# A change to a kernel

A Trainium2 kernel in raw Bass. Each change is traced through the code before it is run; then its result is given, and at the end why.

## The inputs

From the reference program:

~~~python
D_MODEL = 1024
BATCH = 1
SEQ = 256
DEPTH = 2
N_EVEN = (DEPTH + 1) // 2
N_ODD = DEPTH // 2
EPS = 1e-6
GM_GROUPS = 4
GM_CH = D_MODEL // 8
GM_WIDTH = GM_GROUPS * GM_CH
GM_CHUNK = 128
POOL_WINDOWS = (2, 4, 8, 16)
POOL_GROUPS = len(POOL_WINDOWS)
POOL_CH = D_MODEL // 8
POOL_WIDTH = POOL_GROUPS * POOL_CH
POOL_MAXW = max(POOL_WINDOWS)
EVEN_IN = 2 * GM_WIDTH + POOL_WIDTH
EVEN_MIX = GM_WIDTH + POOL_WIDTH
DA_HEADS = D_MODEL // 128
DA_QK_DIM = 64
DA_V_DIM = 2 * DA_QK_DIM
DA_Q_WIDTH = DA_HEADS * 2 * DA_QK_DIM
DA_V_WIDTH = DA_HEADS * DA_V_DIM
ODD_IN = 2 * DA_Q_WIDTH + DA_V_WIDTH
Q_BLOCK = 128
ROPE_THETA = 10000.0
PEER_HEADS = 8
PEER_NKEYS = 128
PEER_EXPERTS = PEER_NKEYS * PEER_NKEYS
PEER_QDIM = 256
PEER_HALF = PEER_QDIM // 2
PEER_TOPK = 16
PEER_TOKEN_BLOCK = 128
DEPTH_2 = 1
N_MEM = 256
D_MIX = D_MODEL
HEAD_DIM = 64
RET_WIDTH = D_MIX // 2
RWKV_WIDTH = D_MIX - RET_WIDTH
RET_HEADS = RET_WIDTH // HEAD_DIM
RWKV_HEADS = RWKV_WIDTH // HEAD_DIM
def setup_inputs(seed=0):
    out = dict(first_inputs(seed))
    for name, value in second_inputs(seed + 1).items():
        if name != "x":
            out[name + "_2"] = value
    return out
def setup_inputs(seed=0):
    import zlib
    import numpy as np
    out = dict(_drawn_inputs(seed))
    spreads = {}
    factors = {'norm_mix': 3.981,
     'norm_ffn': 3.41,
     'ev_g_v': 8.0,
     'ev_b_s': 7.454,
     'ev_pool_scale': 6.049,
     'od_lam_q1': 8.0,
     'od_g_sub': 7.06,
     'ret_gn_w_2': 2.876,
     'ret_gn_b_2': 7.042,
     'rwkv_w_up_2': 8.0,
     'rwkv_a0_2': 3.865,
     'rwkv_a_up_2': 3.745,
     'rwkv_k_k_2': 3.352,
     'rwkv_k_a_2': 2.755,
     'rwkv_gn_w_2': 3.26,
     'rwkv_gn_b_2': 7.379,
     'norm_xattn_2': 8.0,
     'norm_mem_2': 7.089,
     'norm_mlp_2': 5.928}
    for name, (base, spread) in spreads.items():
        noise = np.random.default_rng([zlib.crc32(name.encode()), seed]).standard_normal(out[name].shape)
        drawn = base * np.exp(spread * noise) if base else spread * noise
        out[name] = __import__('jax').numpy.asarray(drawn.astype(out[name].dtype))
    for name, factor in factors.items():
        out[name] = (out[name] * factor).astype(out[name].dtype)
    return out
~~~

## The kernel

This version passes the check below. Parts that the changes do not touch are left out, as marked.

~~~python
import math
import numpy as np
import concourse.bass as bass
from concourse import mybir
F32 = mybir.dt.float32
F32R = mybir.dt.float32r
I32 = mybir.dt.int32
U32 = mybir.dt.uint32
ALU = mybir.AluOpType
ACT = mybir.ActivationFunctionType
AX_X = mybir.AxisListType.X
P = 128
D = 1024
KB = D // P
T = 256
TT = T // P
BANK = 512
RING = 4
HEADS, TOPK, KEYS = 8, 16, 128
# ... lines 20 to 29 left out
def shape_constants():
# ... lines 31 to 61 left out
    attn_mask = np.concatenate([diag, np.zeros((P, P), np.float32), diag], axis=1)
# ... lines 63 to 75 left out
    before = (s < t) & chunk_same
# ... lines 77 to 87 left out
        self.sem = nc.alloc_semaphore(name)
# ... lines 89 to 93 left out
class Chain:
    def __init__(self, signal, engine):
        self.steps, self.engine, self.n = signal, engine, 0
    def __call__(self, instruction):
        self.n += 1
        instruction.then_inc(self.steps.sem, 1)
        self.engine.wait_ge(self.steps.sem, self.steps.at(self.n))
# ... lines 101 to 125 left out
class Core:
    def __init__(self, nc, dram):
# ... lines 128 to 151 left out
        self.work = sb("work", [P, 512])
        self.squares = sb("squares", [P, 2, T])
        self.kept = sb("kept", [P, 16 * T])
        self.kv = view(self.kept, 0, 16, T)
        self.later = view(self.kept, 0, 2, D)
# ... lines 157 to 162 stand in the diff
        self.mod = sb("mod", [P, 2, 48])
        self.gain = sb("gain", [P, 4, KB])
        self.trig = sb("trig", [P, 4, T])
        self.pick = Picks(sb, self.kept[:, 3 * D + RING * P:4 * D].rearrange("p (t a b) -> p t a b", t=TT, a=TOPK))
# ... lines 167 to 171 left out
    def sig(self, name):
        if name not in self.flags:
            self.flags[name] = Signal(self.nc, name)
        return self.flags[name]
# ... lines 176 to 178 left out
    def col(self, name, n=None):
        a, b = COLS[name]
        return self.cols[:, a:b] if n is None else self.cols[:, a + n:a + n + 1]
    def keep_warm(self, count, bank=7):
        for _ in range(count):
            self.nc.tensor.matmul(self.bank[bank][:], self.c("zeros"), self.const[:, 0:BANK], start=True, stop=True)
# ... lines 185 to 252 left out
    def sum_squares(self, pe):
# ... lines 254 to 256 left out
        self.nc.tensor.matmul(sums, self.c("ones"), self.work[:, T:2 * T], start=True, stop=False)
# ... lines 258 to 261 left out
    def take_root(self, act, root):
        summed, logged = self.sig("square_sums"), self.sig("root_logged")
        act.wait_ge(summed.sem, summed.at(1))
        self.nc.scalar.activation(root, self.bank[4][:, 0:T], ACT.Ln, bias=self.c("eps"), scale=1.0 / D).then_inc(logged.sem, 1)
        act.wait_ge(logged.sem, logged.at(1))
        return self.nc.scalar.activation(root, root, ACT.Exp, scale=-0.5)
# ... lines 268 to 270 left out
    def square_apart(self, act, parts, src, n, ready=None):
        squared = self.sig("squared")
        if ready is not None:
# ... lines 274 to 304 left out
    def product(self, out, slot, rhs, k, start, stop):
        high, low = self.high[:, slot, k * P:(k + 1) * P], self.low[:, slot, k * P:(k + 1) * P]
        skip = not (start or stop)
        mm = None
# ... lines 309 to 315 stand in the diff
        multiplied, rounded, lowered = sig("norm_scaled"), sig("norm_rounded"), sig("norm_lowered")
        seg, k = self.take_segment()
        following = self.segments[k + 1] if (squares is not None or aside_act is not None) and k + 1 < len(self.segments) else None
        blocks = seg.count // groups
        per_turn = RING * groups
        scaled = view(self.arena, 0, KB, T)
        with nc.Block() as block:
            @block.sync
            def _(sp):
                for dst, name in loads:
                    sp.dma_start(dst, self.dram[name]).then_inc(loaded.sem, 16)
                self.stream(sp, seg, k)
                if loads:
                    sp.wait_ge(loaded.sem, loaded.at(16 * len(loads)))
            @block.tensor
            def _(pe):
                def begin(turn, b, g):
                    slot = (b * groups + g) % RING
                    if g == 0:
                        pe.wait_ge(free.sem, turn * RING + free.at(b + 1 - RING))
                    pe.wait_ge(sig(f"low{slot}_ready").sem,
                               turn * groups + ((b * groups + g) // RING + seg.first // RING + 1))
                    return slot
                def part(b, g, slot, c):
                    x = (rhs_high[:, g * KB + c, :], rhs_low[:, g * KB + c, :])
                    mm = self.product(self.bank[b][:, 0:T], slot, x, c, g + c == 0, g == groups - 1 and c == KB - 1)
                    if c == KB - 1:
                        mm.then_inc(used.sem, 1)
                def tiles(turn, only=range(RING)):
                    for b in only:
                        for g in range(groups):
# ... lines 347 to 349 left out
                if norm is None:
                    with pe.Fori(0, blocks // RING) as turn:
                        tiles(turn)
                else:
# ... lines 354 to 363 left out
                    if blocks > RING:
                        with pe.Fori(1, blocks // RING) as turn:
                            tiles(turn)
                if squares is not None:
                    self.sum_squares(pe)
                    self.keep_warm(ROOT_IDLE)
            def take_out(eng):
                def finish(i, t):
                    b = t // groups
                    eng.wait_ge(used.sem, i * per_turn + (seg.first + RING + t + 1))
                    take(i * RING + b, self.bank[b][:, 0:T]).then_inc(free.sem, 1)
# ... lines 375 to 380 left out
            written_out = norm is not None or squares is not None or aside is not None
            @block.scalar
            def _(act):
                finish, make = take_out(act) if engine == "scalar" else nothing, make_high(act)
                if not written_out:
                    self.paced(act, seg, per_turn, RING - 1, make, finish, groups, prepared=True)
                    return
                if squares is not None:
                    self.prepare_root()
                if norm is not None:
                    shift = norm[2]
                    for c in range(KB):
                        act.wait_ge(multiplied.sem, multiplied.at(c + 1))
# ... lines 394 to 399 stand in the diff
                    if done:
                        finish(n // per_turn, n % per_turn)
                    if squares is not None and done and last:
                        self.square(act, squares, n // groups, free if squares is self.x else None)
                    if n + RING - 1 < seg.count:
                        make(n // per_turn, n % per_turn + RING - 1)
                    elif following:
                        self.make_high(act, following, 0, n + RING - 1 - seg.count)
# ... lines 408 to 413 stand in the diff
            def _(dve):
                finish, make = take_out(dve) if engine == "vector" else nothing, make_low(dve)
                if not written_out:
                    self.paced(dve, seg, per_turn, RING - 1, make, finish, groups, prepared=True)
                    return
                if norm is not None:
                    src, gain, shift, by = norm
                    def low(c):
                        dve.wait_ge(rounded.sem, rounded.at(c + 1))
                        high = self.h_high[:, c, :].bitcast(F32)
                        if shift is None:
# ... lines 425 to 429 left out
                    for c in range(KB):
                        nc.vector.scalar_tensor_tensor(out=scaled[:, c, :], in0=src[:, c, :], scalar=gain[:, c:c + 1], in1=by,
# ... lines 432 to 435 left out
                steps = iter(()) if aside is None else aside(dve)
                for n in range(seg.count):
                    done = (n + 1) % groups == 0
                    if done:
                        if squares is not None and n // groups >= 2:
                            self.add_square(dve, n // groups - 1)
# ... lines 442 to 444 left out
                    elif following:
                        self.make_low(dve, following, 0, n + RING - 1 - seg.count)
                    for _ in range(per_tile):
                        next(steps, None)
                for _ in steps:
                    pass
        if squares is not None:
            self.close_root()
        if norm is not None:
            for s in (multiplied, rounded, lowered):
                s.close(KB)
        free.close(blocks)
        loaded.close(16 * len(loads))
    def copy_to(self, dst, func=ACT.Identity, offset=0):
        return lambda n, bank: self.nc.scalar.activation(dst[:, n + offset, :], bank, func)
    def add_to_x(self, gate=None):
        def fn(n, bank):
            x = self.x[:, n, :]
            if gate is None:
                return self.nc.vector.tensor_tensor(x, bank, x, ALU.add)
            return self.nc.vector.scalar_tensor_tensor(out=x, in0=bank, scalar=gate(n), in1=x, op0=ALU.mult, op1=ALU.add)
        return fn
# ... lines 467 to 470 left out
        eng.wait_ge(loaded.sem, loaded.at(16 * len(pairs)))
        return 16 * len(pairs)
# ... lines 473 to 479 stand in the diff
    if n < EARLY_MODS:
        n = (n - FIRST_MODS) % 16
        return core.arena[:, (16 + n) * D:(17 + n) * D]
    return core.later[:, n % 2, :]
def load_modulations(core, sp, q):
    first = FIRST_MODS + 4 * q
    buffer = core.arena[:, (16 + 4 * (q % 4)) * D:(20 + 4 * (q % 4)) * D].rearrange("p (n c) -> p n c", n=4)
    tiles = core.dram["ada_first"][first:first + 4].rearrange("n p c -> p n c")
    sp.dma_start(buffer, tiles).then_inc(core.sig(f"mod_chunk{q}_loaded").sem, 16)
def modulations(core, dve, blocks):
    nc, sig = core.nc, core.sig
    step, weighed = sig("mod_step"), sig("mod_weighed")
    link = Chain(step, dve)
    mod = core.mod[:].rearrange("p l n -> p (l n)")
    def biased(first, last):
        part = mod[:, first:last]
        link(nc.vector.tensor_tensor(part, part, core.col("ada_b")[:, first:last], ALU.add))
    def gain(layer, which, name):
        scale = core.mod[:, layer, (3 * which + 1) * KB:(3 * which + 2) * KB]
        link(nc.vector.scalar_tensor_tensor(out=core.gain[:, 2 * layer + which, :], in0=scale, scalar=1.0,
                                            in1=core.col(f"{name}{layer}"), op0=ALU.add, op1=ALU.mult))
    for n in blocks:
        if n < FIRST_MODS:
            dve.wait_ge(sig(f"mod{n}_loaded").sem, 16)
        elif n < EARLY_MODS:
            dve.wait_ge(sig(f"mod_chunk{(n - FIRST_MODS) // 4}_loaded").sem, 16)
        else:
            dve.wait_ge(sig(f"mod_slot{n % 2}_loaded").sem, 16 * ((n - EARLY_MODS) // 2 + 1))
        block = modulation_block(core, n)
        i = nc.vector.scalar_tensor_tensor(out=block, in0=block, scalar=1.0, in1=core.silu[:], op0=ALU.mult, op1=ALU.mult,
# ... lines 510 to 515 stand in the diff
            biased(0, 2 * KB)
            gain(0, 0, "norm_mix")
        elif n == 3 * KB - 1:
            biased(2 * KB, 3 * KB)
# ... lines 520 to 528 stand in the diff
def load_later_modulation(core, eng, n):
    if n >= 2 * MODS:
        return
    i = n - EARLY_MODS
    if i >= 2:
        eng.wait_ge(core.sig("mod_weighed").sem, i - 1)
# ... lines 535 to 541 stand in the diff
        eng.dma_start(table[c], zeros).then_inc(cleared.sem, 16)
class MemoryProjection:
    def __init__(self, core):
        self.core = core
        self.seg, k = core.take_segment()
        self.following = core.segments[k + 1]
        self.used, self.kept = core.sig("tiles_used"), core.sig("memory_kept")
# ... lines 549 to 560 left out
    def lows(self, eng, *tiles):
        for n in tiles:
            self.low(eng, n)
            yield
    def bank(self, n):
        return self.core.bank[6 + n % 2][:, 0:T]
    def multiply(self, pe, *tiles):
        core = self.core
        for n in tiles:
            core.wait_turn(pe, self.seg, n // RING, n % RING)
            if n >= 2:
                pe.wait_ge(self.kept.sem, self.kept.at(n - 1))
# ... lines 573 to 575 left out
    def wait_kept(self, pe, n):
        pe.wait_ge(self.kept.sem, self.kept.at(n + 1))
    def keep(self, act, *tiles):
        core = self.core
        for n in tiles:
            act.wait_ge(self.used.sem, self.seg.first + RING + n + 1)
            core.nc.scalar.activation(core.kv[:, n, :], self.bank(n), ACT.Identity).then_inc(self.kept.sem, 1)
def setup(core):
    nc, sig = core.nc, core.sig
    row_loaded, cols_loaded, tables = sig("row_loaded"), sig("cols_loaded"), sig("tables_loaded")
    silu_kept = sig("silu_kept")
    with nc.Block() as block:
        @block.sync
        def _(sp):
            def load_first(n):
                sp.dma_start(modulation_block(core, n), core.dram["ada_first"][n]).then_inc(sig(f"mod{n}_loaded").sem, 16)
# ... lines 592 to 601 left out
        def _(act):
# ... lines 603 to 611 left out
            for k in range(KB):
                core.square_apart(act, view(core.scratch, 0, KB, T), core.x, k)
            core.take_root(act, core.work[:, 0:T])
# ... lines 615 to 621 stand in the diff
            core.sum_parts(pe, view(core.scratch, 0, KB, T))
            core.keep_warm(12)
        @block.vector
        def _(dve):
# ... lines 626 to 629 left out
            for n, _ in enumerate(modulations(core, dve, range(0, FIRST_MODS))):
# ... lines 631 to 634 left out
def angle_parts(core):
    A = core.arena
    return (A[:, 8192:8192 + 2 * T].bitcast(I32), view(A, 8704, 2, T), A[:, 9216:9216 + T], view(A, 9472, 4, T))
def angles(core, dve, loads):
# ... lines 639 to 641 left out
    dve.wait_ge(loaded.sem, loaded.at(16 * loads))
    link(nc.vector.tensor_copy(pos_f, pos.rearrange("p (n t) -> p n t", n=2)))
    for which, freq in enumerate(("inv_freq_a", "inv_freq_b")):
        for quarter in range(2):
            out = angle[:, 2 * which + quarter, :]
            link(nc.vector.tensor_scalar(out, pos_f[:, which, :], core.c(freq), None, ALU.mult))
            yield
            link(nc.vector.tensor_scalar(turns, out, 1.0 / (2 * math.pi), 0.25 * quarter, ALU.mult, ALU.add))
            yield
            link(nc.vector.tensor_scalar(turns, turns, ROUND, None, ALU.add))
            yield
            link(nc.vector.tensor_scalar(turns, turns, ROUND, None, ALU.subtract))
            yield
# ... lines 655 to 657 left out
            for part in (high, mid, low):
                link(nc.vector.scalar_tensor_tensor(out=out, in0=turns, scalar=-part, in1=out,
                                                    op0=ALU.mult, op1=ALU.add))
                yield
            if quarter:
                link(nc.vector.tensor_scalar(out, out, math.pi / 2, None, ALU.add))
                yield
            link(nc.vector.tensor_scalar(out, out, 3.1415925, -3.1415925, ALU.min, ALU.max))
            yield
# ... lines 667 to 672 left out
def token_major(core, jobs, aside=None):
    nc, sig = core.nc, core.sig
    turned, kept = sig("turned"), sig("turned_kept")
    groups = []
    for src, dst in jobs:
        blocks = src.shape[1]
# ... lines 679 to 681 left out
    with nc.Block() as block:
        @block.tensor
        def _(pe):
            for n, (src, dst, t, b) in enumerate(groups):
                if n >= 4:
                    pe.wait_ge(kept.sem, kept.at(n - 3))
                transposes(core, pe, [src[:, b + i, t * P:(t + 1) * P] for i in range(4)], [core.bank[n % 4]], turned)
        @block.scalar
        def _(act):
            for n, (src, dst, t, b) in enumerate(groups):
                act.wait_ge(turned.sem, turned.at(n + 1))
                nc.scalar.activation(dst[:, t, b * P:(b + 4) * P], core.bank[n % 4][:], ACT.Identity).then_inc(kept.sem, 1)
# ... lines 694 to 700 left out
def even_mixer(core):
    nc, sig, A = core.nc, core.sig, core.arena
    proj = view(A, 2048, 12, T)
# ... lines 704 to 706 left out
    centred, squares, tokens = view(A, 5120, 4, T), view(A, 6144, 4, T), view(A, 7168, 2, 4 * P)
# ... lines 708 to 710 left out
    mask, cat = A[:, 13952:14080], view(A, 14336, 8, T)
# ... lines 712 to 716 left out
    root = core.work[:, 0:T]
    with nc.Block() as block:
# ... lines 719 to 737 left out
        def _(act):
# ... lines 739 to 742 left out
            nc.scalar.activation(root, var, ACT.Sqrt, bias=core.c("eps"), scale=1.0 / 512).then_inc(rooted.sem, 1)
# ... lines 744 to 773 left out
    token_major(core, [(centred, tokens)], aside=lambda dve: modulations(core, dve, range(30, 34)))
# ... lines 775 to 806 left out
    core.linear("vector", core.add_to_x(lambda n: core.mod[:, 0, n + 2 * KB:n + 2 * KB + 1]),
                aside=lambda dve: modulations(core, dve, range(34, 40)), squares=core.x, root=core.work[:, 0:T])
def mixer_norm(core, layer):
    return core.x, core.gain[:, 2 * layer, :], core.mod[:, layer, 0:KB], core.work[:, 0:T]
# ... lines 811 to 814 left out
def peer_queries(core, layer):
    nc, sig, A = core.nc, core.sig, core.arena
    queries, keys = view(A, 0, 16, T), view(A, 4096, 16, KEYS)
    loads = [(A[:, 4096:4096 + 16 * KEYS], f"peer_keys{layer}")]
    turning = layer == 0
    if turning:
        core.linear("scalar", core.copy_to(queries), loads=loads + [(angle_parts(core)[0], "positions")],
                    aside=lambda dve: angles(core, dve, len(loads) + 1), per_tile=3, norm=ffn_norm(core, layer))
    else:
        core.linear("scalar", core.copy_to(queries), loads=loads, norm=ffn_norm(core, layer))
    scored, kept = sig("keys_scored"), sig("key_scores_kept")
    with nc.Block() as block:
        @block.tensor
        def _(pe):
            for g in range(TT * 4):
                t, first = g // 4, (g % 4) * 4
                if g >= 4:
                    pe.wait_ge(kept.sem, kept.at(g - 3))
# ... lines 833 to 838 left out
        def _(act):
            for g in range(TT * 4):
                act.wait_ge(scored.sem, scored.at(g + 1))
                nc.scalar.activation(core.arena[:, SCORES_AT + g * BANK:SCORES_AT + (g + 1) * BANK], core.bank[g % 4][:], ACT.Identity) \
                    .then_inc(kept.sem, 1)
# ... lines 844 to 856 left out
def pick_experts(core, link, scores, t, h):
# ... lines 858 to 907 left out
    yield
    for s in range(2):
        i = nc.vector.tensor_tensor(b.sums[:, s], b.sums[:, s], b.at_f[:, t, s, :].unsqueeze(1).to_broadcast([P, 16, 16]), ALU.mult)
    link(i)
    yield
# ... lines 913 to 915 left out
    yield
    if t == 0:
        link(nc.vector.scalar_tensor_tensor(out=b.expert[:], in0=chosen[:, 0], scalar=float(P), in1=chosen[:, 1],
                                            op0=ALU.mult, op1=ALU.add))
        link(nc.vector.scalar_tensor_tensor(out=b.expert[:], in0=b.expert[:], scalar=float(P),
                                            in1=core.c("token").to_broadcast([P, TOPK]), op0=ALU.mult, op1=ALU.add))
        nc.vector.tensor_copy(b.spot[:, h], b.expert[:]).then_inc(core.sig("experts_picked").sem, 1)
    elif h == HEADS - 1:
        nc.vector.tensor_copy(b.firsts[:], b.chosen[:, 0, 1]).then_inc(core.sig("experts_picked").sem, 1)
    yield
# ... lines 926 to 935 left out
def load_gates(core, sp, layer, n):
    slot = n % RING
    if n >= RING:
        weighed = core.sig("acts_weighed")
        sp.wait_ge(weighed.sem, weighed.at(n - RING + 1))
# ... lines 941 to 947 left out
def peer_scores(core, layer):
    nc, sig = core.nc, core.sig
    used, free, step, picked = sig("tiles_used"), sig("bank_free"), sig("dve_step"), sig("experts_picked")
    exped, gated, turned, cleared = sig("gates_exped"), sig("gates_ready"), sig("turned"), sig("table_cleared")
# ... lines 952 to 956 left out
    gates = lambda n: b.expo[:, 0, n, :].unsqueeze(1) if n < HEADS else b.expo[:, 1]
    exp_at = {picked_at(h) + 2: h for h in range(HEADS)} | {PICKED_BY + 2: HEADS}
    gate_at = {picked_at(h) + 4: h for h in range(HEADS)} | {GATED_BY: HEADS}
    with nc.Block() as block:
# ... lines 961 to 967 stand in the diff
        @block.tensor
        def _(pe):
            with pe.Fori(0, P // RING) as turn:
# ... lines 971 to 981 left out
        def _(act):
            for n in range(P):
# ... lines 984 to 989 left out
                    core.make_high(act, following, 0, ahead - P)
                if ahead in exp_at:
# ... lines 992 to 999 stand in the diff
            scatter_gates(core, pool, layer, range(SCATTERED_EARLY))
        @block.vector
# ... lines 1002 to 1012 stand in the diff
                    total = b.total[:, 0:1] if h < HEADS else b.total[:, HEADS:2 * HEADS]
                    of = gates(h)
# ... lines 1015 to 1017 left out
                    nc.vector.tensor_tensor(of, of, total.unsqueeze(2).to_broadcast(list(of.shape)), ALU.mult) \
                        .then_inc(gated.sem, 1)
                while done < all_steps and done * PICKED_BY < n * all_steps:
                    next(picking)
# ... lines 1022 to 1034 left out
def peer_weigh(core, layer):
    nc, sig, b = core.nc, core.sig, core.pick
# ... lines 1037 to 1040 left out
    groups, ring, size = P // 4, 4, [P, 4, P]
    scattered, gated, cleared = sig("gates_scattered"), sig("gates_ready"), sig("table_cleared")
# ... lines 1043 to 1047 left out
    with nc.Block() as block:
# ... lines 1049 to 1057 left out
        def _(pe):
            def difference(g):
# ... lines 1060 to 1065 left out
                nc.tensor.matmul(out, b.firsts[:], eye[:, at:at + 4].unsqueeze(2).to_broadcast(size), start=True, stop=False)
                nc.tensor.matmul(out, eye, minus_iota.unsqueeze(1).to_broadcast(size), start=False, stop=True).then_inc(differ.sem, 1)
# ... lines 1068 to 1129 left out
def peer_output(core, layer):
    nc, sig = core.nc, core.sig
    used, summed, rounded, split = sig("tiles_used"), sig("experts_summed"), sig("act_rounded"), sig("act_split")
    early, late, turned = sig("early_tokens_kept"), sig("late_tokens_kept"), sig("turned")
    kept = sig("x_kept")
    seg, k = core.take_segment()
    following = core.segments[k + 1]
    beside = layer == 0
# ... lines 1138 to 1141 left out
    squares = view(core.arena, 4096, KB, T)
    weighed = sig("acts_weighed")
    mem_loaded, mem_squared, mem_added, mem_summed, mem_logged = (
        sig(n) for n in ("mem_loaded", "mem_squared", "mem_added", "mem_summed", "mem_logged"))
    mem_total = core.work[:, T:2 * T]
    with nc.Block() as block:
        @block.sync
        def _(sp):
            if not beside:
# ... lines 1151 to 1160 left out
        def _(pe):
# ... lines 1162 to 1179 left out
            if not beside:
# ... lines 1181 to 1194 left out
        def _(act):
            ahead = RING - 1
            for n in range(P):
                if n >= ahead:
                    act.wait_ge(used.sem, seg.first + RING + n - ahead + 1)
# ... lines 1200 to 1207 stand in the diff
                    if m >= 2:
                        act.wait_ge(mem_added.sem, max(1, m - 2))
                    nc.scalar.activation(core.squares[:, m % 2, :], core.mem[:, m, :], ACT.Square).then_inc(mem_squared.sem, 1)
            core.prepare_root()
            if not beside:
                act.wait_ge(mem_summed.sem, 1)
                nc.scalar.activation(mem_total, core.bank[0][:, 0:T], ACT.Ln, bias=core.c("eps"), scale=1.0 / D).then_inc(mem_logged.sem, 1)
# ... lines 1215 to 1221 left out
            for d in range(KB):
                core.square_apart(act, squares, core.x, d, kept)
            core.make_high(act, following, 0, 2)
# ... lines 1225 to 1231 stand in the diff
                slot = n % RING
                dve.wait_ge(rounded.sem, rounded.at(n + 1))
                nc.vector.tensor_tensor(core.act_low[:, slot, :], acts[:, n, :], core.act_high[:, slot, :].bitcast(F32),
# ... lines 1235 to 1237 left out
                if beside and n >= 9 and n % 4 == 1:
                    next(steps, None)
                if not beside and n >= 44 and n % 8 == 4 and 1 <= n // 8 - 5 < KB:
# ... lines 1241 to 1254 left out
            for d in range(KB):
                if d % 2 == 0:
                    dve.wait_ge(turned.sem, turned.at(d // 2 + 1))
                core.add_to_x(lambda n: core.mod[:, layer, 5 * KB + n:5 * KB + n + 1])(
                    d, core.bank[d // 2][:, (d % 2) * T:(d % 2 + 1) * T]).then_inc(kept.sem, 1)
# ... lines 1260 to 1265 left out
    kept.close(KB)
    core.close_parts_root()
    for s in (rounded, split, weighed):
# ... lines 1269 to 1276 left out
def rope(core, src, dst, pairs, cos, sin, clearing=False, memory=None):
    nc, sig = core.nc, core.sig
# ... lines 1279 to 1281 left out
    cosb, sinb = (a.unsqueeze(1).to_broadcast(two) for a in (cos, sin))
    side = core.scratch[:, 0:4 * BANK].rearrange("p (b n t) -> p b n t", b=4, n=2)
    with nc.Block() as block:
        @block.tensor
        def _(pe):
# ... lines 1287 to 1291 left out
            if memory is None:
# ... lines 1293 to 1295 left out
        if memory is not None:
# ... lines 1297 to 1304 left out
            @block.scalar
            def _(act):
                clear_table(core, act, 1)
# ... lines 1308 to 1314 stand in the diff
        @block.vector
        def _(dve):
            link = Chain(step, dve)
# ... lines 1318 to 1329 left out
def block_rms(core, src, blocks, ones, count, eps, squares, root, centre=None, memory=None, tiles=(), highs=(), lows=()):
    nc, sig = core.nc, core.sig
    step, meaned, squared, summed, logged = (sig(n) for n in ("dve_step", "mean_ready", "squared", "square_sums", "logged"))
    flat = lambda a: a.rearrange("p n t -> p (n t)")
    banks = blocks // 2
    src_f, squares_f, root_f = flat(src), flat(squares), flat(root)
    with nc.Block() as block:
        @block.tensor
        def _(pe):
            if centre is not None:
# ... lines 1340 to 1346 left out
            if memory is None:
# ... lines 1348 to 1350 left out
        if memory is not None:
# ... lines 1352 to 1355 left out
        def _(act):
            core.prepare_root()
            if memory is not None:
# ... lines 1359 to 1365 left out
            if memory is not None:
                memory.keep(act, *tiles)
        @block.vector
        def _(dve):
            link = Chain(step, dve)
            for n in range(banks):
                part = slice(n * BANK, (n + 1) * BANK)
                if centre is not None:
# ... lines 1374 to 1381 left out
            if memory is not None:
                memory.low(dve, *lows)
    step.close(step.used)
    meaned.close(banks if centre is not None else 0)
    for s in (squared, summed, logged):
        s.close(banks)
def odd_mixer(core):
    nc, sig, A = core.nc, core.sig, core.arena
    proj, turned, tokens, o = view(A, 0, 24, T), view(A, 6144, 16, T), view(A, 10240, 2, 8 * P), view(A, 12288, 8, T)
    squares, root = view(A, 14336, 8, T), view(A, 16384, 8, T)
    mask = A[:, 18432:18432 + 384]
    probs = A[:, 18816:18816 + 2 * 768].rearrange("p (b m k) -> p b m k", b=2, m=2)
    combined, combined_T = view(A, 20352, 2, 384), view(A, 21120, 2, 384)
# ... lines 1395 to 1401 stand in the diff
    with nc.Block() as block:
        @block.tensor
        def _(pe):
            core.keep_warm(3)
        @block.vector
        def _(dve):
            link = Chain(step, dve)
            for i in range(2):
                link(nc.vector.tensor_tensor(product, lam[:, 2 * i], lam[:, 2 * i + 1], ALU.mult))
                link(nc.vector.tensor_reduce(minus_lam[:, i:i + 1], product, AX_X, ALU.add))
            nc.vector.tensor_scalar(gain, core.col("od_g_sub"), 1.0 - LAM_INIT, None, ALU.mult).then_inc(sig("lam_summed").sem, 1)
# ... lines 1413 to 1423 left out
    scored, peaked, exped, weighed, flipped, kept, mixed = (sig(x) for x in (
        "heads_scored", "heads_peaked", "heads_exped", "heads_weighed", "heads_flipped", "flips_kept", "heads_mixed"))
    scored_taken, mixed_taken = sig("scores_taken"), sig("mixed_taken")
    of = lambda a, h, m, i: a[:, 4 * (h % 2) + 2 * i + m:4 * (h % 2) + 2 * i + m + 1]
# ... lines 1428 to 1430 left out
    with nc.Block() as block:
        @block.tensor
        def _(pe):
# ... lines 1434 to 1444 left out
            for h in range(HEADS):
                if h + 2 < HEADS:
                    scores(h + 2)
                pe.wait_ge(weighed.sem, weighed.at(h + 1))
                if h >= 2:
                    pe.wait_ge(kept.sem, kept.at(h - 1))
# ... lines 1451 to 1455 left out
                pe.wait_ge(kept.sem, kept.at(h + 1))
# ... lines 1457 to 1464 left out
        def _(dve):
            link = Chain(step, dve)
            def peaks(h):
                dve.wait_ge(scored.sem, scored.at(h + 1))
                if h >= 2:
                    dve.wait_ge(weighed.sem, weighed.at(h - 1))
                s = probs[:, h % 2]
                for m in range(2):
                    i = nc.vector.scalar_tensor_tensor(out=s[:, m], in0=core.bank[2 * (h % 2) + m][:, 0:384], scalar=0.125,
                                                       in1=mask, op0=ALU.mult, op1=ALU.add)
# ... lines 1475 to 1481 left out
            for h in range(HEADS):
# ... lines 1483 to 1499 left out
                j.then_inc(weighed.sem, 1)
            step.used = link.n
        @block.scalar
        def _(act):
            for h in range(HEADS + 1):
# ... lines 1505 to 1515 left out
                if h < HEADS:
                    act.wait_ge(flipped.sem, flipped.at(h + 1))
                    src, dst = core.bank[4 + h % 2], combined_T[:, h % 2]
                    nc.scalar.activation(dst, src[:, 0:384], ACT.Identity).then_inc(kept.sem, 1)
    step.close(step.used)
    for s in (scored, peaked, exped, weighed, flipped, kept, mixed, scored_taken, mixed_taken):
        s.close(HEADS)
    block_rms(core, o, 8, "ones", P, core.c("eps"), squares, root)
    with nc.Block() as block:
        @block.vector
# ... lines 1526 to 1532 stand in the diff
    with nc.Block() as block:
        @block.vector
        def _(dve):
            for k in range(KB):
                nc.vector.scalar_tensor_tensor(out=core.x[:, k, :], in0=core.x[:, k, :], scalar=core.col(gain, k), in1=root,
                                               op0=ALU.mult, op1=ALU.mult).then_inc(kept.sem, 1)
        @block.scalar
        def _(act):
            core.prepare_root()
            for k in range(KB):
                core.square_apart(act, squares, core.x, k, kept)
            core.take_root(act, root)
# ... lines 1545 to 1549 left out
    kept.close(KB)
    core.close_parts_root()
def second_projection(core):
    nc, sig = core.nc, core.sig
    multiplied, rounded = sig("mem_scaled"), sig("mem_rounded")
    scaled, gain, root = view(core.arena, 14592, KB, T), core.col("norm_mem_2"), core.work[:, T:2 * T]
    def on_vector(dve):
        for c in range(KB):
            nc.vector.scalar_tensor_tensor(out=scaled[:, c, :], in0=core.mem[:, c, :], scalar=gain[:, c:c + 1], in1=root,
                                           op0=ALU.mult, op1=ALU.mult).then_inc(multiplied.sem, 1)
            yield
            yield
            dve.wait_ge(rounded.sem, rounded.at(c + 1))
            nc.vector.tensor_tensor(core.mem_low[:, c, :], scaled[:, c, :], core.mem_high[:, c, :].bitcast(F32), ALU.subtract)
            yield
    def on_scalar(act):
        for c in range(KB):
            yield
            act.wait_ge(multiplied.sem, multiplied.at(c + 1))
            nc.scalar.activation(core.mem_high[:, c, :], scaled[:, c, :], ACT.Identity).then_inc(rounded.sem, 1)
            yield
            yield
    core.linear("scalar", core.copy_to(view(core.arena, 0, 32, T)), norm=plain_norm(core, "norm_mix_2"), aside=on_vector,
                aside_act=on_scalar)
    multiplied.close(KB)
    rounded.close(KB)
def scaled_and_shifted(core, dst, src, gain, bias):
    for b in range(4):
        i = core.nc.vector.tensor_scalar(dst[:, b, :], src[:, b, :], core.col(gain, b), core.col(bias, b), ALU.mult, ALU.add)
    return i
def retention(core, memory):
    nc, sig, A = core.nc, core.sig, core.arena
    proj, turned, tokens = view(A, 0, 31, T), view(A, 10496, 8, T), view(A, 12544, 2, 4 * P)
    decay, scores = view(A, 13568, 8, 3 * P), view(A, 16640, 8, 3 * P)
    y, cat = view(A, 19712, 4, T), view(A, 20736, 8, T)
    rope(core, proj[:, 0:8], turned, 4, core.trig[:, 3, :], core.trig[:, 2, :], memory=memory)
# ... lines 1586 to 1592 left out
    later = [(A[:, 31744:31744 + 512], "rwkv_up"), (A[:, 32256:32768], "rwkv_g_up"), (core.scratch[0:32, 3584:4096], "rwkv_g_up_tail"),
             (core.scratch[:, 2048:2048 + 8 * P], "rwkv_masks")]
    n = [0]
    with nc.Block() as block:
# ... lines 1597 to 1631 left out
        def _(dve):
# ... lines 1633 to 1637 left out
            dve.wait_ge(loaded.sem, loaded.at(16 * (1 + len(later))))
# ... lines 1639 to 1658 left out
    centred, squares, root = view(A, 13568, 4, T), view(A, 14592, 4, T), view(A, 15616, 4, T)
# ... lines 1660 to 1662 left out
    with nc.Block() as block:
# ... lines 1664 to 1670 left out
        def _(act):
            nc.scalar.activation(squares, proj[:, 12:16], ACT.Silu).then_inc(gated.sem, 1)
# ... lines 1673 to 1684 left out
def rwkv(core, memory):
    nc, sig, A = core.nc, core.sig, core.arena
    proj, cat = view(A, 0, 31, T), view(A, 20736, 8, T)
# ... lines 1688 to 1694 left out
    sig_w, a, gate, kk, squares, norm = area(0), area(2), area(3), area(4), area(5), area(6)
    hidden, sums = sig("hidden_ready"), sig("low_rank_ready")
    with nc.Block() as block:
        @block.scalar
        def _(act):
            nc.scalar.activation(low[0:64], low[0:64], ACT.Tanh)
            nc.scalar.activation(proj[:, 29], proj[:, 29], ACT.Sigmoid)
            nc.scalar.activation(proj[0:32, 30], proj[0:32, 30], ACT.Sigmoid).then_inc(hidden.sem, 1)
# ... lines 1703 to 1739 left out
    with nc.Block() as block:
# ... lines 1741 to 1772 left out
        def _(act):
# ... lines 1774 to 1780 left out
            nc.scalar.activation(norm, norm, ACT.Exp, scale=-0.5).then_inc(rooted.sem, 1)
# ... lines 1782 to 1790 left out
    upto, before, inverse, rest = area(7), area(8), area(9), area(10)
# ... lines 1792 to 1835 left out
    token_major(core, [(a_in, a_tok), (b_end, b_tok), (k_end, k_tok), (v, v_tok)], aside=lambda dve: memory.lows(dve, 12, 13, 14))
# ... lines 1837 to 1847 left out
    def tile(t):
# ... lines 1849 to 1851 left out
        mask = lambda i: masks[:, i, :].unsqueeze(1).to_broadcast([P, 4, P])
# ... lines 1853 to 1875 left out
        with nc.Block() as block:
# ... lines 1877 to 1895 left out
            def _(dve):
                for level in range(6):
                    for g in range(2):
                        dve.wait_ge(full.sem, full.at(4 * level + g + 1))
                        nc.vector.tensor_tensor(M1[:, 4 * g:4 * g + 4, :], bank4(g), mask(level), ALU.mult).then_inc(out_ready.sem, 1)
# ... lines 1901 to 2004 left out
    centred, squares, root = area(0), area(1), area(2)
# ... lines 2006 to 2043 left out
def cross_attention(core):
    nc, sig, A = core.nc, core.sig, core.arena
# ... lines 2046 to 2052 left out
    scored, peaked, exped, weighed, flipped, kept, mixed, mixed_taken = (sig(x) for x in (
        "heads_scored", "heads_peaked", "heads_exped", "heads_weighed", "heads_flipped", "flips_kept", "heads_mixed", "mixed_taken"))
    scale = 1.0 / 16
    with nc.Block() as block:
        @block.tensor
        def _(pe):
# ... lines 2059 to 2067 left out
            for h in range(4):
                if h + 1 < 4:
                    scores(h + 1)
                pe.wait_ge(weighed.sem, weighed.at(h + 1))
                if h >= 2:
                    pe.wait_ge(kept.sem, kept.at(h - 1))
# ... lines 2074 to 2078 left out
                pe.wait_ge(kept.sem, kept.at(h + 1))
# ... lines 2080 to 2088 left out
        def _(dve):
            link = Chain(step, dve)
            for h in range(4):
# ... lines 2092 to 2099 left out
                j.then_inc(weighed.sem, 1)
            step.used = link.n
        @block.scalar
        def _(act):
            for h in range(5):
# ... lines 2105 to 2116 left out
                if h < 4:
                    act.wait_ge(flipped.sem, flipped.at(h + 1))
                    s = slice(2 * (h % 2), 2 * (h % 2) + 2)
                    nc.scalar.activation(probs_T[:, s, :], core.bank[2 + h % 2][:].rearrange("p (m t) -> p m t", m=2),
                                         ACT.Identity).then_inc(kept.sem, 1)
# ... lines 2122 to 2147 left out
def layouts(i):
# ... lines 2149 to 2158 left out
    for layer in range(2):
# ... lines 2160 to 2179 left out
    for layer in range(2):
# ... lines 2181 to 2191 left out
    out["od_lam"] = np.ascontiguousarray(np.tile(np.stack(
# ... lines 2193 to 2219 left out
def store(core, out):
    nc = core.nc
    stored, scaled = core.sig("stored"), core.sig("norm_scaled")
    gain, root = core.col("norm_final_2"), core.work[:, 0:T]
# ... lines 2224 to 2235 left out
def program(nc, dram, out, steps=STEPS, source=None):
    core = Core(nc, dram)
    for name in SEGMENTS:
        core.add_segment(name)
    for _, step in steps:
# ... lines 2241 to 2259 left out
~~~

## The check

Each version is built for the chip and then run in the instruction-level simulator with its race detector on. The run must end, and the outputs must be finite and agree with the reference within bounds. A version can fail by a data race, a semaphore race, a deadlock, NaN or inf, wrong values, a read of memory that it has not written, or a refusal by the build. The simulator fills memory that was never written with NaN and refuses most reads of bytes that still belong to an earlier tile.

## Change 1, to the kernel above

~~~diff
--- before.py
+++ after.py
@@ -157,6 +157,7 @@
         self.mem = view(self.kept, 0, KB, T)
         self.silu = self.kept[:, 2 * D:3 * D]
         self.gates = view(self.kept, 3 * D, RING, P)
+        self.zeros = self.kept[:, 3 * D:4 * D]
         self.table = [nc.dram_tensor(f"gate_table{layer}", (P * P * P, 1), F32, kind="Internal").ap() for layer in range(2)]
         self.const = sb("const", [P, dram["resident"].shape[1]])
         self.cols = sb("cols", [P, dram["cols"].shape[1]])
@@ -309,7 +310,7 @@
         for i, (w, x) in enumerate(((high, rhs[0]), (high, rhs[1]), (low, rhs[0]))):
             mm = self.nc.tensor.matmul(out, w, x, start=(start and i == 0), stop=(stop and i == 2), skip_group_check=skip)
         return mm
-    def linear(self, engine, take, groups=1, rhs=None, loads=(), aside=None, per_tile=1, norm=None, squares=None, root=None, aside_act=None):
+    def linear(self, engine, take, groups=1, rhs=None, loads=(), aside=None, per_tile=1, norm=None, squares=None, root=None, aside_act=None, issue=None):
         nc, sig = self.nc, self.sig
         free, used, loaded = sig("bank_free"), sig("tiles_used"), sig("small_loaded")
         rhs_high, rhs_low = rhs or (self.h_high, self.h_low)
@@ -394,6 +395,7 @@
                         bias = 0.0 if shift is None else shift[:, c:c + 1]
                         nc.scalar.activation(self.h_high[:, c, :], scaled[:, c, :], ACT.Identity, bias=bias).then_inc(rounded.sem, 1)
                 steps = iter(()) if aside_act is None else aside_act(act)
+                issued = iter(()) if issue is None else issue(act)
                 for n in range(seg.count):
                     last = n + 1 == seg.count
                     done = (n + 1) % groups == 0
@@ -408,6 +410,7 @@
                     if squares is not None and done and not last:
                         self.square(act, squares, n // groups, free if squares is self.x else None)
                     next(steps, None)
+                    next(issued, None)
                 if squares is not None:
                     self.take_root(act, root)
             @block.vector
@@ -473,7 +476,10 @@
 MODS = 6 * KB
 FIRST_MODS = 2 * KB
 EARLY_MODS = 5 * KB
-LATER = 2 * MODS - EARLY_MODS
+IN_KEYS, IN_VALUES, IN_ODD = 12, 28, 12
+MIXED_BY = EARLY_MODS + IN_KEYS + IN_VALUES
+ODD_BY = MIXED_BY + IN_ODD
+KEYS_FROM = P - 2 * IN_KEYS
 def modulation_block(core, n):
     if n < FIRST_MODS:
         return core.arena[:, n * D:(n + 1) * D]
@@ -510,6 +516,9 @@
                                            accum_out=mod[:, n:n + 1])
         if n + 1 in (2 * KB, 3 * KB, 5 * KB, 2 * MODS):
             link(i)
+        elif n + 1 == MIXED_BY:
+            i.then_inc(weighed.sem, 1)
+            dve.wait_ge(weighed.sem, n + 1 - EARLY_MODS)
         elif n >= EARLY_MODS:
             i.then_inc(weighed.sem, 1)
         if n == 2 * KB - 1:
@@ -520,9 +529,11 @@
         elif n == 5 * KB - 1:
             biased(3 * KB, 5 * KB)
             gain(0, 1, "norm_ffn")
+        elif n == MIXED_BY - 1:
+            biased(EARLY_MODS, MIXED_BY)
+            gain(1, 0, "norm_mix")
         elif n == 2 * MODS - 1:
-            biased(EARLY_MODS, 2 * MODS)
-            gain(1, 0, "norm_mix")
+            biased(MIXED_BY, 2 * MODS)
             gain(1, 1, "norm_ffn")
         yield
     step.close(link.n)
@@ -535,7 +546,7 @@
     eng.dma_start(modulation_block(core, n), core.dram["ada_later"][i]).then_inc(core.sig(f"mod_slot{n % 2}_loaded").sem, 16)
 CLEARINGS = 4
 def clear_table(core, eng, layer):
-    cleared, zeros = core.sig("table_cleared"), core.later[:, 0, :].unsqueeze(1).to_broadcast([P, P * P // D // CLEARINGS, D])
+    cleared, zeros = core.sig("table_cleared"), core.zeros.unsqueeze(1).to_broadcast([P, P * P // D // CLEARINGS, D])
     table = core.table[layer].rearrange("(p c n w) o -> c p n (w o)", p=P, c=CLEARINGS, w=D)
     eng.wait_ge(core.sig("zeros_made").sem, layer + 1)
     for c in range(CLEARINGS):
@@ -615,7 +626,7 @@
             core.first_parts(act, "high")
         @block.gpsimd
         def _(pool):
-            nc.gpsimd.memset(core.later[:, 0, :], 0.0).then_inc(sig("zeros_made").sem, 1)
+            nc.gpsimd.memset(core.zeros, 0.0).then_inc(sig("zeros_made").sem, 1)
         @block.tensor
         def _(pe):
             pe.wait_ge(tables.sem, 16)
@@ -961,7 +972,6 @@
         @block.sync
         def _(sp):
             if layer == 0:
-                sp.wait_ge(cleared.sem, 16 * CLEARINGS)
                 for n in range(EARLY_MODS, EARLY_MODS + 2):
                     load_later_modulation(core, sp, n)
             core.stream(sp, seg, k)
@@ -992,8 +1002,8 @@
                     h = exp_at[ahead]
                     act.wait_ge(picked.sem, picked.at(h + 1))
                     nc.scalar.activation(gates(h), gates(h), ACT.Exp).then_inc(exped.sem, 1)
-                if layer == 0 and n % RING == RING - 1 and 3 <= n // RING < LATER // 2 + 3:
-                    load_later_modulation(core, act, EARLY_MODS + n // RING - 1)
+                if layer == 0 and n >= KEYS_FROM and n % 2 == 0:
+                    load_later_modulation(core, act, EARLY_MODS + 2 + (n - KEYS_FROM) // 2)
         @block.gpsimd
         def _(pool):
             pool.wait_ge(cleared.sem, 16 * CLEARINGS * (layer + 1))
@@ -1002,11 +1012,12 @@
         def _(dve):
             link = Chain(step, dve)
             picking = (i for t in range(TT) for h in range(HEADS) for i in pick_experts(core, link, scores, t, h))
-            steps = modulations(core, dve, range(EARLY_MODS, EARLY_MODS + LATER // 2))
+            steps = modulations(core, dve, range(EARLY_MODS, EARLY_MODS + IN_KEYS))
             done, all_steps = 0, TT * HEADS * PICK_STEPS
+            dve.wait_ge(cleared.sem, 16 * CLEARINGS * (layer + 1))
             for n in range(RING - 1, P):
                 core.make_low(dve, seg, n - n % RING, n % RING)
-                if layer == 0 and n >= 10 and n % RING == 2:
+                if layer == 0 and n >= KEYS_FROM and n % 2 == 0:
                     next(steps, None)
                 if n in gate_at:
                     h = gate_at[n]
@@ -1200,8 +1211,8 @@
                     core.make_high(act, seg, n - n % RING, n % RING)
                 act.wait_ge(weighed.sem, weighed.at(n + 1))
                 nc.scalar.activation(core.act_high[:, n % RING, :], acts[:, n, :], ACT.Identity).then_inc(rounded.sem, 1)
-                if beside and n >= 12 and n % 4 == 0:
-                    load_later_modulation(core, act, EARLY_MODS + LATER // 2 + n // 4 - 1)
+                if beside and n >= 12 and n % 4 == 0 and n // 4 - 1 < IN_VALUES + 2:
+                    load_later_modulation(core, act, EARLY_MODS + IN_KEYS + n // 4 - 1)
                 if not beside and n >= 40 and n % 8 == 0 and n // 8 - 5 < KB:
                     m = n // 8 - 5
                     act.wait_ge(mem_loaded.sem, 16)
@@ -1225,7 +1236,7 @@
             core.take_root(act, core.work[:, 0:T])
         @block.vector
         def _(dve):
-            steps = modulations(core, dve, range(EARLY_MODS + LATER // 2, 2 * MODS))
+            steps = modulations(core, dve, range(EARLY_MODS + IN_KEYS, MIXED_BY))
             for n in range(P):
                 if n + 1 < P and n + 1 >= WEIGHED_EARLY:
                     weigh(core, dve, acts, n + 1)
@@ -1308,7 +1319,7 @@
         @block.gpsimd
         def _(pool):
             if clearing:
-                nc.gpsimd.memset(core.later[:, 0, :], 0.0).then_inc(sig("zeros_made").sem, 1)
+                nc.gpsimd.memset(core.zeros, 0.0).then_inc(sig("zeros_made").sem, 1)
             for n in range(pairs):
                 nc.gpsimd.tensor_tensor(dst[:, 2 * n:2 * n + 2, :], src[:, 2 * n:2 * n + 2, :], cosb, ALU.mult) \
                     .then_inc(straight.sem, 1)
@@ -1395,7 +1406,18 @@
     lam = A[:, 21888:21888 + 256].rearrange("p (n d) -> p n d", n=4)
     peak, total, minus_lam = A[:, 22144:22152], A[:, 22152:22160], A[:, 22160:22164]
     product, gain = A[:, 22164:22164 + 64], A[:, 22228:22229]
-    core.linear("scalar", core.copy_to(proj), loads=[(mask, "attn_mask"), (lam, "od_lam")], norm=mixer_norm(core, 1))
+    def every_second(dve, blocks):
+        for _ in modulations(core, dve, blocks):
+            yield
+            yield
+    def loads(act, blocks):
+        for n in blocks:
+            yield
+            load_later_modulation(core, act, n)
+            yield
+    core.linear("scalar", core.copy_to(proj), loads=[(mask, "attn_mask"), (lam, "od_lam")], norm=mixer_norm(core, 1),
+                aside=lambda dve: every_second(dve, range(MIXED_BY, ODD_BY)),
+                issue=lambda act: loads(act, range(MIXED_BY + 2, ODD_BY + 2)))
     rope(core, proj[:, 0:16], turned, 8, core.trig[:, 1, :], core.trig[:, 0, :], clearing=True)
     token_major(core, [(proj[:, 16:24], tokens)])
     step, act_step = sig("dve_step"), sig("lam_exped")
@@ -1526,7 +1548,9 @@
         def _(dve):
             nc.vector.scalar_tensor_tensor(out=o, in0=o, scalar=gain, in1=root, op0=ALU.mult, op1=ALU.mult)
     core.split(o, core.h_high, core.h_low)
-    core.linear("vector", core.add_to_x(lambda n: core.mod[:, 1, n + 2 * KB:n + 2 * KB + 1]), squares=core.x, root=core.work[:, 0:T])
+    core.linear("vector", core.add_to_x(lambda n: core.mod[:, 1, n + 2 * KB:n + 2 * KB + 1]), squares=core.x, root=core.work[:, 0:T],
+                aside=lambda dve: every_second(dve, range(ODD_BY, 2 * MODS)),
+                issue=lambda act: loads(act, range(ODD_BY + 2, 2 * MODS)))
 def norm_in_place(core, gain):
     nc, kept = core.nc, core.sig("x_kept")
     root, squares = core.work[:, 0:T], view(core.arena, 4096, KB, T)
~~~

### Trace

1. The diff, hunk by hunk.
- `Core`: `zeros` = `kept[:, 3072:4096]`, over `gates` (3072..3583) and the part given to `Picks` (3584..4095).
- `linear`: new `issue`, with one `next(issued, None)` per trip on the scalar engine.
- Constants: `IN_KEYS` 12, `MIXED_BY` 80, `ODD_BY` 92, `KEYS_FROM` 104; `LATER` goes.
- `modulations`: an increment and wait at block 79; bias and gain split at 80.
- `clear_table`, `setup`, `rope`: `core.zeros` replaces `later[:, 0, :]`.
- `peer_scores`: sync loses its `cleared` wait, vector gains one; loads and steps use even n from 104.
- `peer_output`: loads bounded, steps over 52..79.
- `odd_mixer`: blocks 80..91 and 92..95 join its two `linear` calls.

2. Bytes of `zeros`. `later` is columns 0..2047, `silu` 2048..3071, `zeros` 3072..4095. The setup memset therefore touches neither `later` nor `silu`. Can a picker overwrite the zeros while the clearing DMA reads them? The `Picks` slice reshapes to [P, 2, 16, 16], which matches `b.sums`, and `pick_experts` writes it on the vector engine. The new `dve.wait_ge(cleared.sem, 16 * CLEARINGS * (layer + 1))` precedes the loop that advances `picking`: 64 for layer 0, 128 for layer 1. Four DMAs of 16 per layer make exactly those totals, and the Trainium skill (DMA page) says a full count means all data has landed, so the source has been read. Closed for the sums.

3. The `gates` ring. Its loads fetch scattered gates from the table, and scattering begins after `pool.wait_ge(cleared.sem, ...)`. The body of `load_gates` is partly left out. The layer 1 memset in `rope` comes after layer 0's weighing, whose results the intervening projections consume. `clear_table` there waits `zeros_made >= 2`. The printed lines show no overlap in time.

4. Removed sync wait. `sp.wait_ge(cleared.sem, 16 * CLEARINGS)` kept loads 40 and 41 off `later` while it held the zeros. The zeros are now elsewhere, so these DMAs write bytes that the clearing does not read. Closed by `self.zeros = self.kept[:, 3 * D:4 * D]`.

5. `peer_scores` counts. Vector even n 104, 106, ..., 126 gives 12 steps: blocks 40..51. Scalar issues `42 + (n - 104) // 2`: 42 at 104, 47 at 114, 53 at 126. Load 42 has i = 2 and waits `mod_weighed >= 1`, which is block 40 at vector n = 104. Load 53 waits 12, which is block 51 at vector n = 126. Block 42 at vector 108 needs the load issued at scalar 104.
Can the wait close a cycle? Vector 104 needs the high part of tile 104, which runs three tiles ahead on scalar, and the step precedes any gate wait of its trip. An exp at scalar trip a has key a + 3 and needs picks of about vector trip a + 1; that vector trip needs loads no later than scalar a − 3. Every such chain leads back to an earlier trip of the same engine. No cycle. The generator is not visibly exhausted, but its `link.n` is 0, so a missed `step.close` changes nothing.

6. `peer_output` counts. Vector calls `next(steps)` at n = 9, 13, ..., 125: 30 calls for 28 blocks 52..79. Block 79 falls at n = 117. Is `step.close(link.n)` reached, now that a later `modulations` chain needs the new base? The 29th call, at n = 121, ends the generator and closes 2 (bias and gain). It is reached.
Scalar at n = 12 loads 54 and waits 13 (block 52, vector n = 9); at n = 64 loads 67 and waits 26 (block 65, vector n = 61); at n = 120 loads 81 and waits 40 (block 79, vector n = 117). At n = 124 the test 30 < 30 fails.

7. Block 79. Increments for 40..79 number 40, and `dve.wait_ge(weighed.sem, n + 1 - EARLY_MODS)` waits 40. Only block 79 itself supplies the fortieth; block 80 comes later on the same queue, so no other increment meets this wait. `biased(40, 80)` then reads finished accumulators. `gain(1, 0)` reads indices 56..63; the layer 1 mixer shift is 48..55, its output gate 64..71, layer 0's last gate 40..47. All lie under 80 and are biased before use. `gain(1, 1)` reads 80..87 after `biased(80, 96)`; the layer 1 PEER shift 72..79 was biased once, in the first part. No index is biased twice or missed.

8. First odd `linear`: `proj` has 24 tiles, one group. `loads` yields once before each load, so scalar trips 1, 3, ..., 23 issue 82..93, all twelve. `every_second` runs block 80 + j at vector trip 2j: 80 at 0, 86 at 12, 91 at 22; the drain `for _ in steps` finishes it.
Load 82 + k waits 41 + k, which is block 80 + k at vector trip 2k, one trip earlier than the load. Vector trip 2k first makes the low part of tile 2k + 3, whose high part scalar made at trip 2k. Block 82 + k at vector 2k + 4 follows the issue at scalar 2k + 1. No cycle.
Slot check: block 80 waits `mod_slot0_loaded >= 336`; loads 40, 42, ..., 80 are 21, giving 336. A later load of that slot waits for the block's own weighing, so two loads never share the semaphore in flight.

9. Loads 92 and 93 may still land during `rope`, which memsets zeros. Its memset covers 3072..4095 and the loads 0..2047. `silu` must survive to block 95: the printed writers of `kept` in between are `later`, `gates`, `Picks` and `zeros`, none of them in 2048..3071; `mem` is gated by `not beside` in layer 1, afterwards.

10. Second odd `linear`: 8 tiles, vector takes results, `squares` set, so `written_out` is true and `issue` runs. Scalar trips 1 and 3 load 94 and 95, waiting 53 (block 92, vector trip 0) and 54 (block 93, vector trip 2). Vector trip 2 first does `add_square(1)`, needing scalar's square at trip 1, which comes before `next(issued)`. Vector trips 4 and 6 take blocks 94 and 95. The square of tile 3 precedes load 95 on scalar. No cycle.
Block 95 uses `link(i)`, and `biased(80, 96)` also reads the accumulators of 80..94. Those precede it on the strictly FIFO vector queue, and the last load's waits prove 92 and 93 complete. Is 94 finished? The Trainium skill (VectorE page) says a held or following operation needs a semaphore for a direct read-after-write, with one intervening operation removing the staleness; block 95 intervenes and its completion is waited for. Closed.

11. Legality. The memset operand is a plain [P, 1024] fp32 SBUF slice, and the broadcast source keeps shape [P, 4, 1024]. Scalar already issues these DMAs. Hidden uses of `LATER` cannot be checked; every printed use is replaced.

12. Weighing. The riskiest access is `zeros` lying over the picking scratch; `dve.wait_ge(cleared.sem, 16 * CLEARINGS * (layer + 1))` closes it. The next is the chain base of `mod_step`, closed by the 29th `next`. No fault was found, so the forecast is that the version passes; the residue lies in left-out lines.

Verdict before the run: it passes the check (chance of passing: 87 in 100).

### Result

The version passed the check. It also gave the right result on a Trainium2 chip.

## Why change 1 passed

A near version failed with a data race:

~~~text
RaceCondition: Single-core race (core 0)
WRITE(kept) without proper synchronization with prior op WRITE(kept) that updates mod_slot0_loaded to 432, but this WRITE only waited on mod_slot0_loaded >= 416. The prior op is SDMA packets on HWDGE queue of Activation (qActDynamicHW) engines 0,1,2,3,4,5,6,7,8,9,10,11,12,13,14,15 (#58 on engine 0).
Prior Instruction I-7408 : ACT DMACopy wait:S[mod_weighed]>=51 out=[dt.float32@kept_set:[[4096, 128], [1, 1024]]] in=[dt.float32@ada_later_dram_set+6815744:[[1024, 128], [1, 1024]]] queue=qActDynamicHW mode=Copy oob_is_err=True cce_op=AluOpType.bypass single_packet=False ant_dge_precooked=True  update:S[mod_slot0_loaded]+=16
[cut]
~~~

From that version to this one:

~~~diff
--- before.py
+++ after.py
@@ -158,4 +158,5 @@
         self.silu = self.kept[:, 2 * D:3 * D]
         self.gates = view(self.kept, 3 * D, RING, P)
+        self.zeros = self.kept[:, 3 * D:4 * D]
         self.table = [nc.dram_tensor(f"gate_table{layer}", (P * P * P, 1), F32, kind="Internal").ap() for layer in range(2)]
         self.const = sb("const", [P, dram["resident"].shape[1]])
@@ -546,5 +547,5 @@
 CLEARINGS = 4
 def clear_table(core, eng, layer):
-    cleared, zeros = core.sig("table_cleared"), core.later[:, 0, :].unsqueeze(1).to_broadcast([P, P * P // D // CLEARINGS, D])
+    cleared, zeros = core.sig("table_cleared"), core.zeros.unsqueeze(1).to_broadcast([P, P * P // D // CLEARINGS, D])
     table = core.table[layer].rearrange("(p c n w) o -> c p n (w o)", p=P, c=CLEARINGS, w=D)
     eng.wait_ge(core.sig("zeros_made").sem, layer + 1)
@@ -626,5 +627,5 @@
         @block.gpsimd
         def _(pool):
-            nc.gpsimd.memset(core.later[:, 0, :], 0.0).then_inc(sig("zeros_made").sem, 1)
+            nc.gpsimd.memset(core.zeros, 0.0).then_inc(sig("zeros_made").sem, 1)
         @block.tensor
         def _(pe):
@@ -972,5 +973,4 @@
         def _(sp):
             if layer == 0:
-                sp.wait_ge(cleared.sem, 16 * CLEARINGS)
                 for n in range(EARLY_MODS, EARLY_MODS + 2):
                     load_later_modulation(core, sp, n)
@@ -1015,4 +1015,5 @@
             steps = modulations(core, dve, range(EARLY_MODS, EARLY_MODS + IN_KEYS))
             done, all_steps = 0, TT * HEADS * PICK_STEPS
+            dve.wait_ge(cleared.sem, 16 * CLEARINGS * (layer + 1))
             for n in range(RING - 1, P):
                 core.make_low(dve, seg, n - n % RING, n % RING)
@@ -1319,5 +1320,5 @@
         def _(pool):
             if clearing:
-                nc.gpsimd.memset(core.later[:, 0, :], 0.0).then_inc(sig("zeros_made").sem, 1)
+                nc.gpsimd.memset(core.zeros, 0.0).then_inc(sig("zeros_made").sem, 1)
             for n in range(pairs):
                 nc.gpsimd.tensor_tensor(dst[:, 2 * n:2 * n + 2, :], src[:, 2 * n:2 * n + 2, :], cosb, ALU.mult) \
~~~

The easiest place to break was the layer 1 clearing inside `rope`. In the first odd `linear`, `range(MIXED_BY + 2, ODD_BY + 2)` loads blocks up to 93. Block 92, though, is weighed only in the later `linear`, by `range(ODD_BY, 2 * MODS)`. So load 92 can still be landing in `core.later[:, 0, :]` while `rope` runs.

The near version's memset wrote that slot. Its message fits: I-7408 waits `mod_weighed` 51, which is load 92 (i = 52). Loads 40, 42, ..., 92 are 27, hence 432. The last slot 0 wait made by then is block 90's, 16 * 26 = 416. The second writer is cut from the message; among the printed writers of that slot, only the Pool memset in `rope` falls between load 92 and block 92's wait, since load 94 waits for block 92.

Here `self.zeros = self.kept[:, 3 * D:4 * D]` and `nc.gpsimd.memset(core.zeros, 0.0)` put the zeros in 3072..4095, while `later` is 0..2047. The new home overlaps the gate ring and picking scratch, and `dve.wait_ge(cleared.sem, 16 * CLEARINGS * (layer + 1))` holds picking until the clearing DMAs have finished.

The deciding rule comes from the message, with the DMA skill page agreeing: only the full semaphore count shows that a load has landed.

The trace in hindsight. The forecast was right. Step 9 decided it: it saw that loads 92 and 93 may still be landing during `rope`, and that the memset covers other columns. Step 2 closed the risk of the new home for the picking scratch, and step 3 found no overlap in time for the gate ring. No step's conclusion proved false here. Step 10 was wrong to have the VectorE page count held operations among those that need a semaphore: by the page, a held one starts only when every earlier Vector instruction has finished. Its conclusion stands without that word.

Step 12 ranked the picking scratch as riskiest; the near version's run puts weight on step 9 instead. Step 2 identified the `Picks` slice with `b.sums` by shape, and steps 3 and 5 leaned on the left-out body of `load_gates` and on left-out lines about tiles made ahead. The pass settles those doubts for the simulator, and the result also reports a right chip run.

To carry over. When DMA loads are spread over later phases, list which loads remain unconsumed at each phase boundary, and check every scratch write in the next phase against their destination slots. If scratch moves to avoid them, check who first writes its new bytes and what that writer waits for.
